# A change to a kernel

A Trainium2 kernel in Tile. Each change is traced through the code before it is run; then its result is given, and at the end why.

## The inputs

From the reference program:

~~~python
D_MODEL = 1024
BATCH = 1
SEQ = 2048
DEPTH = 1
D_MIX = D_MODEL
D_SSM = D_MIX // 2
D_CONV = D_MIX - D_SSM
SSM_GROUP = 16
N_SSM_GROUPS = D_SSM // SSM_GROUP
SSM_STATE = 64
CONV_HEAD_DIM = 64
N_CONV_HEADS = D_CONV // CONV_HEAD_DIM
CONV_WIDTH = 3
D_IN_PROJ = D_SSM + 3 * D_CONV
D_FF = 4 * D_MODEL
RMS_EPS = 1e-6
DT_MIN = 1e-3
DT_MAX = 1e-1
kernel_name = "hymba_s5_shortconv_sandwich_block"
_first_inputs = setup_inputs
_narrow_inputs = setup_inputs
~~~

The reference program's inputs, by name, type and shape:

~~~text
x: float32 [1, 2048, 1024]
g_pre_mix: float32 [1, 1024]
w_in: float32 [1, 1024, 2048]
lam_re: float32 [1, 32, 64]
lam_im: float32 [1, 32, 64]
log_dt: float32 [1, 32]
b_re: float32 [1, 32, 64, 16]
b_im: float32 [1, 32, 64, 16]
c_re: float32 [1, 32, 16, 64]
c_im: float32 [1, 32, 16, 64]
d_skip: float32 [1, 32, 16]
w_glu: float32 [1, 512, 512]
conv_w: float32 [1, 3, 512]
g_ssm_out: float32 [1, 512]
g_conv_out: float32 [1, 512]
w_out: float32 [1, 1024, 1024]
g_post_mix: float32 [1, 1024]
g_pre_mlp: float32 [1, 1024]
w_up: float32 [1, 1024, 4096]
w_down: float32 [1, 4096, 1024]
g_post_mlp: float32 [1, 1024]
~~~

## The kernel

This version passes the check below. Parts that the changes do not touch are left out, as marked.

~~~python
import math
from contextlib import ExitStack
import concourse.bass as bass
import concourse.tile as tile
from concourse import mybir
from concourse._compat import with_exitstack
from concourse.masks import make_identity
F32 = mybir.dt.float32
F32R = mybir.dt.float32r
BF16 = mybir.dt.bfloat16
I32 = mybir.dt.int32
AF = mybir.ActivationFunctionType
ALU = mybir.AluOpType
PSUM = bass.MemoryType.PSUM
DRAM = bass.MemoryType.DRAM
P = 128
D = 1024
L = 2048
DM = 512
NG = 32
NS = 64
GH = 16
DFF = 4096
EPS = 1e-6
TC = 8
NCH = L // TC
BLK = 512
HALF = 1024
CB = BLK // TC
MAGIC = 1.5 * 2.0**23
# ... lines 31 to 33 left out
EXP_C = [1.0 / math.factorial(k) for k in range(1, 8)]
SIN_C = [(-1.0) ** k / math.factorial(2 * k + 1) for k in range(1, 7)]
COS_C = [(-1.0) ** k / math.factorial(2 * k) for k in range(1, 8)]
# ... lines 37 to 40 left out
TWO_PI_BELOW = 6.283185
GELU_A = 1.0 / 0.044715
GELU_S = 2.0 * math.sqrt(2.0 / math.pi) * 0.044715
@with_exitstack
def block_kernel(
# ... lines 46 to 50 left out
    w_cv: bass.AP,
    w_glu: bass.AP,
    w_out: bass.AP,
    w_up: bass.AP,
    w_down: bass.AP,
    lam_re: bass.AP,
# ... lines 57 to 68 left out
    g_pre_mlp: bass.AP,
    g_post_mlp: bass.AP,
    out: bass.AP,
):
    nc = tc.nc
    V, A, G, T = nc.vector, nc.scalar, nc.gpsimd, nc.tensor
    def mm3(ps, lhs, rhs, start, stop):
        (lh, ll), (rh, rl) = lhs, rhs
        T.matmul(ps, lh, rh, start=start, stop=False)
        T.matmul(ps, lh, rl, start=False, stop=False)
        T.matmul(ps, ll, rh, start=False, stop=stop)
    ctx.enter_context(tc.manual_schedule(engines={mybir.EngineType.PE, mybir.EngineType.Pool}))
    const = ctx.enter_context(tc.tile_pool(name="const", bufs=1))
    dram = ctx.enter_context(tc.tile_pool(name="dram", bufs=1, space=DRAM))
    ident = const.tile([P, P], F32, name="ident")
    make_identity(nc, ident)
    ones = const.tile([P, P], F32, name="ones")
    G.memset(ones, 1.0)
    nhalf = const.tile([P, 8], F32, name="nhalf")
    G.memset(nhalf, -0.5)
    gpm = const.tile([P, 8], F32, name="gpm")
    nc.sync.dma_start(out=gpm, in_=g_pre_mix)
    rho = const.tile([P, 16], F32, name="rho")
    s2 = const.tile([P, 16], F32, name="s2")
    ztail = const.tile([P, 4, 2], F32, name="ztail")
    G.memset(ztail, 0.0)
    u_d = [dram.tile([8, P, NCH], F32, name=f"u_d{q}") for q in range(4)]
    y_d = [dram.tile([8, P, NCH], F32, name=f"y_d{q}") for q in range(4)]
    yc_d = [dram.tile([P, L], F32, name=f"yc_d{i}") for i in range(4)]
    x1_d = [dram.tile([P, D], F32, name=f"x1_d{t}") for t in range(16)]
    def rstd(dst, src, n, inv, tmp):
        G.tensor_scalar(tmp[:, :n], src, inv, EPS, op0=ALU.mult, op1=ALU.add)
        G.tensor_tensor(dst, tmp[:, :n], nhalf[:, :n], op=ALU.pow)
    pa = ExitStack()
    prm = pa.enter_context(tc.tile_pool(name="prm", bufs=1, reuse_waits="tile"))
    ssm = pa.enter_context(tc.tile_pool(name="ssm", bufs=1, reuse_waits="tile"))
    act = pa.enter_context(tc.tile_pool(name="act", bufs=1, reuse_waits="tile"))
    psA = pa.enter_context(tc.tile_pool(name="psA", bufs=1, space=PSUM))
    def ps_tile(tag, shape=(P, BLK)):
        return psA.tile(list(shape), F32, name=tag, bufs={"mm": 4, "S": 1, "Y": 1, "pr": 2}[tag])
    def wrk():
        return act.tile([P, BLK], F32, name="wrk", bufs=6)
    def raw_tile():
        return act.tile([P, BLK], F32, name="raw", bufs=6)
    xt_v = xt.rearrange("(k p) t -> p k t", p=P)
    xb = {}
    rb = act.tile([P, 4, BLK], F32, name="rb", bufs=1)
    sqa = {}
    def load_x_k(blk, k, sums):
        raw = raw_tile()
        nc.sync.dma_start(out=raw, in_=xt_v[:, k, blk * BLK:(blk + 1) * BLK])
        h = act.tile([P, BLK], F32R, name="xh", bufs=16)
        l = act.tile([P, BLK], F32R, name="xl", bufs=16)
        A.activation(h, raw, AF.Copy, scale=gpm[:, k:k + 1])
        V.scalar_tensor_tensor(l, raw, gpm[:, k:k + 1], h.bitcast(F32), op0=ALU.mult, op1=ALU.subtract)
        xb.setdefault(blk, {})[k] = (h, l)
        if sums:
            if k == 0:
                sqa[blk] = wrk()
                A.activation(sqa[blk], raw, AF.Square)
            else:
                s = wrk()
                A.activation(s, raw, AF.Square)
                V.tensor_tensor(sqa[blk], sqa[blk], s, op=ALU.add)
    def split(dst_h, dst_l, raw, eng):
        A.activation(dst_h, raw, AF.Copy)
        eng.tensor_tensor(dst_l, raw, dst_h.bitcast(F32), op=ALU.subtract)
    def load_w(src, eng):
        raw = raw_tile()
        nc.sync.dma_start(out=raw, in_=src)
        h = act.tile([P, DM], F32R, name="wh", bufs=8)
        l = act.tile([P, DM], F32R, name="wl", bufs=8)
        split(h, l, raw, eng)
        return h, l
    def load_cv(ct):
        a, b = (load_w(w_cv[ct][:, j, :], V) for j in range(2))
        return [(w[0][:, P * k:P * k + P], w[1][:, P * k:P * k + P]) for w in (a, b) for k in range(4)]
    def proj(ps, w, blk):
        for k in range(8):
            mm3(ps, w[k], xb[blk][k], k == 0, k == 7)
    pss = {}
    def rho_ss(blk):
        p = ps_tile("pr", (P, 4))
        for t in range(4):
            T.matmul(p[:, t:t + 1], sqa[blk][:, t * P:(t + 1) * P], ones[:, 0:1], start=True, stop=True)
        tmp = act.tile([P, 4], F32, name="rtmp", bufs=2)
        V.tensor_scalar(tmp, p, 1.0 / D, EPS, op0=ALU.mult, op1=ALU.add)
        G.tensor_tensor(rho[:, 4 * blk:4 * blk + 4], tmp, nhalf[:, :4], op=ALU.pow)
    def rho_bc(blk):
        p = ps_tile("pr")
        for t in range(4):
            dg = act.tile([P, P], F32, name="dg", bufs=2)
            G.tensor_scalar(dg, ident, rho[:, 4 * blk + t:4 * blk + t + 1], 1.0, op0=ALU.mult, op1=ALU.mult)
            T.matmul(p[:, t * P:(t + 1) * P], ones, dg, start=True, stop=True)
        A.activation(rb[:, blk, :], p, AF.Copy)
    def u_out(q, blk, ps):
        ut = wrk().rearrange("p (s c) -> p s c", s=8)
        V.tensor_tensor(ut, ps.rearrange("p (c s) -> p s c", s=8),
                        rb[:, blk, :].rearrange("p (c s) -> p s c", s=8), op=ALU.mult)
        nc.sync.dma_start(out=u_d[q][:, :, blk * CB:(blk + 1) * CB].rearrange("s p c -> p s c"), in_=ut)
    def t16(name, n=16):
        return prm.tile([P, n], F32, name=name)
    _tmp = [0]
    def tmp16():
        _tmp[0] += 1
        return prm.tile([P, 16], F32, name="ptmp", bufs=10)
    def vexp(dst, src, scale=1.0):
        xs = tmp16()
        V.tensor_scalar(xs, src, scale, 88.7, op0=ALU.mult, op1=ALU.min)
        V.tensor_scalar(xs, xs, -88.0, None, op0=ALU.max)
        k = tmp16()
        V.tensor_scalar(k, xs, 1.0 / math.log(2.0), MAGIC, op0=ALU.mult, op1=ALU.add)
        V.tensor_scalar(k, k, MAGIC, 127.0, op0=ALU.subtract, op1=ALU.min)
        r = tmp16()
        V.scalar_tensor_tensor(r, k, -LN2_HI, xs, op0=ALU.mult, op1=ALU.add)
        V.scalar_tensor_tensor(r, k, -LN2_LO, r, op0=ALU.mult, op1=ALU.add)
        q = tmp16()
        V.tensor_scalar(q, r, EXP_C[6], None, op0=ALU.mult)
        for i in range(5, -1, -1):
            V.scalar_tensor_tensor(q, q, EXP_C[i], r, op0=ALU.add, op1=ALU.mult)
        ki = prm.tile([P, 16], I32, name="ki", bufs=2)
        V.tensor_scalar(ki, k, 127.0, float(2**23), op0=ALU.add, op1=ALU.mult)
        V.scalar_tensor_tensor(dst, q, 1.0, ki.bitcast(F32), op0=ALU.add, op1=ALU.mult)
    pm = {}
    def ssm_params():
        ld = lambda ap, n: cl(ap, n)
        def cl(ap, name, shape=(P, 16)):
            t = prm.tile(list(shape), F32, name=name)
            nc.sync.dma_start(out=t, in_=ap)
            return t
# ... lines 199 to 209 left out
        V.tensor_tensor(lrdt, lr, dt, op=ALU.mult)
        w = t16("w")
        V.tensor_tensor(w, li, dt, op=ALU.mult)
# ... lines 213 to 219 left out
        V.tensor_tensor(wl, w, wh, op=ALU.subtract)
        t1 = t16("t1")
        V.tensor_scalar(t1, wh, INV_C1, None, op0=ALU.mult)
        n1 = tmp16()
        V.tensor_scalar(n1, t1, MAGIC, MAGIC, op0=ALU.add, op1=ALU.subtract)
        f1 = t16("f1")
        V.tensor_tensor(f1, t1, n1, op=ALU.subtract)
        e = t16("e")
        V.tensor_scalar(e, w, INV_C3, None, op0=ALU.mult)
        V.scalar_tensor_tensor(e, wl, INV_C2, e, op0=ALU.mult, op1=ALU.add)
        V.scalar_tensor_tensor(e, wh, INV_C2, e, op0=ALU.mult, op1=ALU.add)
        V.scalar_tensor_tensor(e, wl, INV_C1, e, op0=ALU.mult, op1=ALU.add)
        al = t16("al")
        n2 = tmp16()
        V.tensor_tensor(al, f1, e, op=ALU.add)
        V.tensor_scalar(n2, al, MAGIC, MAGIC, op0=ALU.add, op1=ALU.subtract)
        V.tensor_tensor(f1, f1, n2, op=ALU.subtract)
        V.tensor_tensor(al, f1, e, op=ALU.add)
        h = t16("h")
        V.tensor_scalar(h, al, math.pi, None, op0=ALU.mult)
        z = t16("z")
        V.tensor_tensor(z, h, h, op=ALU.mult)
        sp = tmp16()
        V.tensor_scalar(sp, z, SIN_C[5], None, op0=ALU.mult)
# ... lines 244 to 246 left out
        V.scalar_tensor_tensor(sh, sp, 1.0, h, op0=ALU.add, op1=ALU.mult)
        cp = tmp16()
        V.tensor_scalar(cp, z, COS_C[6], None, op0=ALU.mult)
# ... lines 250 to 252 left out
        V.scalar_tensor_tensor(sn, cp, 1.0, sh, op0=ALU.add, op1=ALU.mult)
        V.tensor_scalar(sn, sn, 2.0, None, op0=ALU.mult)
        cs = t16("cs")
        V.tensor_tensor(cs, sh, sh, op=ALU.mult)
        V.tensor_scalar(cs, cs, -2.0, 1.0, op0=ALU.mult, op1=ALU.add)
        pr = prm.tile([P, 16, 9], F32, name="powr")
        pi = prm.tile([P, 16, 9], F32, name="powi")
# ... lines 260 to 263 left out
        for m in (1, 2, 4):
# ... lines 265 to 268 left out
            ta = prm.tile([P, 16, 4], F32, name="ta")
            tb = prm.tile([P, 16, 4], F32, name="tb")
# ... lines 271 to 273 left out
            ta = prm.tile([P, 16, 4], F32, name="ta")
            tb = prm.tile([P, 16, 4], F32, name="tb")
# ... lines 276 to 280 left out
        V.tensor_tensor(den, lr, lr, op=ALU.mult)
        V.tensor_tensor(d2, li, li, op=ALU.mult)
        V.tensor_tensor(den, den, d2, op=ALU.add)
# ... lines 284 to 291 left out
        V.tensor_tensor(ta_, nr, lr, op=ALU.mult)
        V.tensor_tensor(tb_, ni, li, op=ALU.mult)
        V.tensor_tensor(ta_, ta_, tb_, op=ALU.add)
        V.tensor_tensor(cr_, ta_, den, op=ALU.mult)
        tc_ = tmp16()
        td_ = tmp16()
        V.tensor_tensor(tc_, ni, lr, op=ALU.mult)
        V.tensor_tensor(td_, nr, li, op=ALU.mult)
        V.tensor_tensor(tc_, tc_, td_, op=ALU.subtract)
        V.tensor_tensor(ci_, tc_, den, op=ALU.mult)
        Bbr = prm.tile([P, 16, GH], F32, name="bbr")
        Bbi = prm.tile([P, 16, GH], F32, name="bbi")
        crb = cr_.unsqueeze(2).to_broadcast([P, 16, GH])
        cib = ci_.unsqueeze(2).to_broadcast([P, 16, GH])
        tA = ssm.tile([P, 16, GH], F32, name="tA", tag="big", bufs=7)
        tB = ssm.tile([P, 16, GH], F32, name="tB", tag="big", bufs=7)
        G.tensor_tensor(tA, Br, crb, op=ALU.mult)
        G.tensor_tensor(tB, Bi, cib, op=ALU.mult)
        G.tensor_tensor(Bbr, tA, tB, op=ALU.subtract)
        G.tensor_tensor(tA, Bi, crb, op=ALU.mult)
        G.tensor_tensor(tB, Br, cib, op=ALU.mult)
        G.tensor_tensor(Bbi, tA, tB, op=ALU.add)
        yield
        wr = prm.tile([P, 16, 8], F32, name="pwr")
        wi = prm.tile([P, 16, 8], F32, name="pwi")
# ... lines 317 to 319 left out
        pn = prm.tile([P, 16, 9], F32, name="pown")
        G.tensor_scalar(pn, pr, -1.0, 0.0, op0=ALU.mult, op1=ALU.add)
        fpad = []
        for i in range(4):
            fpad.append([prm.tile([P, 2, 9, GH], F32, name=f"F{i}{r}") for r in range(2)])
# ... lines 325 to 330 left out
        V.tensor_scalar(f8, f1, 8.0, None, op0=ALU.mult)
        V.tensor_scalar(n8, f8, MAGIC, MAGIC, op0=ALU.add, op1=ALU.subtract)
        V.tensor_tensor(f8, f8, n8, op=ALU.subtract)
        V.tensor_scalar(q1, f8, MAGIC14, MAGIC14, op0=ALU.add, op1=ALU.subtract)
        V.tensor_tensor(q2, f8, q1, op=ALU.subtract)
        V.scalar_tensor_tensor(q2, e, 8.0, q2, op0=ALU.mult, op1=ALU.add)
        io = prm.tile([P, 32], F32, name="iota")
# ... lines 338 to 342 left out
        ang = ssm.tile([P, 16, 32], F32, name="ang", tag="big", bufs=7)
        ang2 = ssm.tile([P, 16, 32], F32, name="ang2", tag="big", bufs=7)
        ang3 = ssm.tile([P, 16, 32], F32, name="ang3", tag="big", bufs=7)
        V.tensor_tensor(ang, iob, q1.unsqueeze(2).to_broadcast([P, 16, 32]), op=ALU.mult)
        V.tensor_tensor(ang2, iob, q2.unsqueeze(2).to_broadcast([P, 16, 32]), op=ALU.mult)
        V.tensor_tensor(ang3, ang, ang2, op=ALU.add)
        V.tensor_scalar(ang3, ang3, MAGIC, MAGIC, op0=ALU.add, op1=ALU.subtract)
        V.tensor_tensor(ang, ang, ang3, op=ALU.subtract)
        V.tensor_tensor(ang, ang, ang2, op=ALU.add)
        V.tensor_scalar(ang, ang, 0.5, -0.5, op0=ALU.min, op1=ALU.max)
        rs_ = prm.tile([P, 16, 32], F32, name="rots")
        rc_ = prm.tile([P, 16, 32], F32, name="rotc")
        A.activation(rs_, ang, AF.Sin, scale=TWO_PI_BELOW)
        A.activation(ang2, ang, AF.Abs)
        hpi = prm.tile([P, 1], F32, name="hpi")
        G.memset(hpi, math.pi / 2)
        A.activation(rc_, ang2, AF.Sin, scale=-TWO_PI_BELOW, bias=hpi)
        toep = []
        for i in range(2):
            t = prm.tile([P, 4, P], F32, name=f"toep{i}")
# ... lines 363 to 366 left out
    def cmul(eng, dst, ar, ai, br, bi, shape, tag, an=None, parts=((0, P),)):
        def tmp():
            return ssm.tile(list(shape), F32, name=tag, bufs=2)
        a, b = tmp(), tmp()
        eng.tensor_tensor(a, ar, br, op=ALU.mult)
        eng.tensor_tensor(b, ai, bi, op=ALU.mult)
        for i, (p0, p1) in enumerate(parts):
            eng.tensor_tensor(dst(0, i), a[p0:p1], b[p0:p1], op=ALU.subtract)
        a, b = tmp(), tmp()
        eng.tensor_tensor(a, ar if an is None else an, bi, op=ALU.mult)
        eng.tensor_tensor(b, ai, br, op=ALU.mult)
        for i, (p0, p1) in enumerate(parts):
# ... lines 379 to 381 left out
    def prep_v(j):
        sh = [P, 8, GH]
        g = [ssm.tile(sh, F32, name=f"G{i}", bufs=2) for i in range(2)]
        cmul(G, lambda r, i: g[r],
             pm["wr"][:, j, :].unsqueeze(2).to_broadcast(sh),
             pm["wi"][:, j, :].unsqueeze(2).to_broadcast(sh),
             pm["Bbr"][:, j, :].unsqueeze(1).to_broadcast(sh),
             pm["Bbi"][:, j, :].unsqueeze(1).to_broadcast(sh), sh, "gtmp")
        Gt[j] = g
        sh = [P, 9, GH]
        f = pm["F"][j % 4]
        bc = lambda t: t[:, j, :].unsqueeze(2).to_broadcast(sh)
        cmul(G, lambda r, a: f[r][64 * a:64 * a + 64, a, :, :], bc(pm["pr"]), bc(pm["pi"]),
             pm["Cr"][:, j, :].unsqueeze(1).to_broadcast(sh),
             pm["Ci"][:, j, :].unsqueeze(1).to_broadcast(sh), sh, "ftmp", an=bc(pm["pn"]),
             parts=((0, 64), (64, P)))
        Ft[j] = f
    def prep_pe(p):
        for j in (2 * p, 2 * p + 1):
# ... lines 401 to 403 left out
            W = ssm.tile([P, 2, P], F32, name="W", bufs=4)
# ... lines 405 to 412 left out
        Ksb = ssm.tile([GH, 4, P], F32, name="Ksb", bufs=1)
# ... lines 414 to 421 left out
    def load_u(p):
        U = ssm.tile([P, 4, NCH], F32, name="U", bufs=2)
        q, g0 = p // 2, 4 * (p % 2)
        uv = u_d[q].rearrange("s (g h) c -> g s h c", h=GH)
        for g in range(4):
            nc.sync.dma_start(out=U[:, g, :], in_=uv[g0 + g])
        Ut[p] = U
    def rotation(j):
        sh = [P, 16, 16]
        t = [ssm.tile(sh, F32, name=f"rot{i}", bufs=2) for i in range(2)]
        lo = lambda n: pm[n][:, j, 0:16].unsqueeze(1).to_broadcast(sh)
        hi = lambda n: pm[n][:, j, 16:32].unsqueeze(2).to_broadcast(sh)
        cmul(G, lambda r, i: t[r], hi("rc"), hi("rs"), lo("rc"), lo("rs"), sh, "rtmp_")
        rot[j] = t
    def big():
        return ssm.tile([P, 2, NCH], F32, name="big", bufs=7)
    def ssm_s(j):
        U, W = Ut[j // 2], Wt[j]
        S = ps_tile("S", (P, 2, NCH))
        for r in range(2):
            for a in range(2):
                T.matmul(S[64 * a:64 * a + 64, r, :], W[:, r, 64 * a:64 * a + 64],
                         U[:, 2 * (j % 2) + a, :], start=True, stop=True)
        cs, sn = (t.rearrange("p a b -> p (a b)").unsqueeze(1).to_broadcast([P, 2, NCH]) for t in rot[j])
        tC, tS = big(), big()
        V.tensor_tensor(tC, S, cs, op=ALU.mult)
        V.tensor_tensor(tS, S, sn, op=ALU.mult)
        zi = big()
        V.tensor_tensor(zi[:, 0, :], tC[:, 0, :], tS[:, 1, :], op=ALU.add)
        V.tensor_tensor(zi[:, 1, :], tC[:, 1, :], tS[:, 0, :], op=ALU.subtract)
        zs = big()
        for r in range(2):
# ... lines 454 to 456 left out
        V.tensor_tensor(tC, zs, cs, op=ALU.mult)
        V.tensor_tensor(tS, zs, sn, op=ALU.mult)
        X = big()
        V.tensor_tensor(X[:, 0, :], tC[:, 0, :], tS[:, 1, :], op=ALU.subtract)
        V.tensor_tensor(X[:, 1, :], tS[:, 0, :], tC[:, 1, :], op=ALU.add)
        Xs[j] = X
    def ssm_y(j):
        U, toep, X = Ut[j // 2], Tp[j // 2], Xs[j]
        Y = ps_tile("Y", (P, 2, NCH))
        for a in range(2):
            g = 2 * (j % 2) + a
            T.matmul(Y[:, a, :], toep[:, g, :], U[:, g, :], start=True, stop=False)
            for r in range(2):
                T.matmul(Y[:, a, 1:], Ft[j][r][:, a, 1:9, :].rearrange("p k h -> p (k h)"),
                         X[:, r, 0:NCH - 1], start=False, stop=r == 1)
        s = big()
        A.activation(s, Y, AF.Square)
        V.scalar_tensor_tensor(s, s, GELU_A, Y, op0=ALU.add, op1=ALU.mult)
        A.activation(s, s, AF.Sigmoid, scale=GELU_S)
        V.tensor_tensor(s, Y, s, op=ALU.mult)
        q, g0 = j // 4, 2 * (j % 4)
        yv = y_d[q].rearrange("s (g h) c -> g s h c", h=GH)
        for a in range(2):
            nc.sync.dma_start(out=yv[g0 + a], in_=s[:, a, :])
    wu = []
    for k in range(8):
        load_x_k(2, k, True)
        wu.append(load_w(w_u[k * P:(k + 1) * P, :], V if k % 2 else G))
    def u_block(blk, kmajor, tags, hooks=()):
        pss = [ps_tile(t) for t in tags]
        wq = lambda k, q: tuple(w[:, q * P:(q + 1) * P] for w in wu[k])
        if kmajor:
            for k in range(8):
                for q in range(4):
                    mm3(pss[q], wq(k, q), xb[blk][k], k == 0, k == 7)
            for q in range(4):
                u_out(q, blk, pss[q])
        else:
            for q in range(4):
                for k in range(8):
                    mm3(pss[q], wq(k, q), xb[blk][k], k == 0, k == 7)
                if q < len(hooks):
                    hooks[q]()
                u_out(q, blk, pss[q])
    mm4 = ["mm"] * 4
    for k in range(8):
        load_x_k(3, k, True)
    ps2 = [ps_tile("mm") for _ in range(4)]
    for k in range(8):
        for q in range(4):
            mm3(ps2[q], tuple(w[:, q * P:(q + 1) * P] for w in wu[k]), xb[2][k], k == 0, k == 7)
    rho_ss(2)
    ps3 = [ps_tile("S"), ps_tile("Y"), ps_tile("mm"), ps_tile("mm")]
    def u3(q):
        for k in range(8):
            mm3(ps3[q], tuple(w[:, q * P:(q + 1) * P] for w in wu[k]), xb[3][k], k == 0, k == 7)
    u3(0)
    rho_bc(2)
# ... lines 515 to 517 left out
    for k in range(8):
        load_x_k(0, k, True)
    u3(1)
    rho_bc(3)
# ... lines 522 to 528 left out
    cw = const.tile([P, 3, 4], F32, name="cw")
    nc.sync.dma_start(out=cw, in_=conv_w)
    for k in range(8):
        load_x_k(1, k, True)
    rho_ss(0)
    def hook_b0():
        rho_bc(0)
        rho_ss(1)
    u_block(0, False, mm4, [hook_b0, lambda: rho_bc(1)])
    next(params, None)
    prep_v(0)
# ... lines 540 to 542 left out
    def load_chunk(n):
        i = n % 4
        for g, t in enumerate((i, 8 + i, 4 + i)):
            cvw[n, g] = load_cv(t)
    u_block(1, True, mm4)
    load_chunk(0)
    prep_pe(0)
    load_u(0)
    rotation(0)
    prep_v(2)
    prep_v(3)
    rotation(1)
    events = {}
    for j in range(16):
        g = 1 + round(2.6 * j)
        events.setdefault(g, []).append(("S", j))
        events.setdefault(g + 3, []).insert(0, ("Y", j))
        if j % 2 == 0 and j:
            events.setdefault(max(0, g - 4), []).append(("P", j // 2))
    def hook(g):
        for kind, j in events.get(g, ()):
            if kind == "P":
                prep_pe(j)
                load_u(j)
            elif kind == "S":
                ssm_s(j)
                if j + 2 < 16:
                    rotation(j + 2)
                    if j % 2 == 0 and j + 4 < 16:
                        pass
            else:
                ssm_y(j)
                if j + 4 < 16:
                    prep_v(j + 4)
    g = 0
    for n in range(8):
        hf, i = divmod(n, 4)
        for b in range(2):
            blk = 2 * hf + b
            r2 = act.tile([P, BLK], F32, name="r2", bufs=2)
            A.activation(r2, rb[:, blk, :], AF.Square)
            ps = ps_tile("mm")
            proj(ps, cvw[n, 0], blk)
            hp = wrk()
            V.tensor_tensor(hp, ps, r2, op=ALU.mult)
            hook(g)
            ps = ps_tile("mm")
            proj(ps, cvw[n, 1], blk)
            zz = act.tile([P, BLK + 2], F32, name="zz", bufs=2)
            G.tensor_copy(zz[:, 0:2], ztail[:, i, :])
            V.tensor_tensor(zz[:, 2:], ps, hp, op=ALU.mult)
            G.tensor_copy(ztail[:, i, :], zz[:, BLK:BLK + 2])
            c = wrk()
            A.activation(c, zz[:, 2:], AF.Copy, scale=cw[:, 2, i:i + 1])
            V.scalar_tensor_tensor(c, zz[:, 1:BLK + 1], cw[:, 1, i:i + 1], c, op0=ALU.mult, op1=ALU.add)
            V.scalar_tensor_tensor(c, zz[:, 0:BLK], cw[:, 0, i:i + 1], c, op0=ALU.mult, op1=ALU.add)
            hook(g + 1)
            ps = ps_tile("mm")
            proj(ps, cvw[n, 2], blk)
            yt = wrk()
            V.tensor_tensor(yt, ps, c, op=ALU.mult)
            nc.sync.dma_start(out=yc_d[i][:, blk * BLK:(blk + 1) * BLK], in_=yt)
            hook(g + 2)
            g += 3
            if b == 0 and n + 1 < 8:
                load_chunk(n + 1)
            if n == 3:
                for k in range(8):
                    load_x_k(2 + b, k, False)
    for gg in sorted(events):
        if gg >= g:
            hook(gg)
    pa.close()
    pb = ExitStack()
    sb = pb.enter_context(tc.tile_pool(name="sb", bufs=1, reuse_waits="tile"))
    psB = pb.enter_context(tc.tile_pool(name="psB", bufs=1, space=PSUM))
    def pst(tag, shape=(P, BLK)):
        return psB.tile(list(shape), F32, name=tag, bufs={"A": 4, "B": 2, "C": 2}[tag])
    def b8(dt=F32R):
        return sb.tile([P, 4, 512], dt, name="b8", bufs=18)
    def h2(dt=F32R):
        return sb.tile([P, 512], dt, name="h2", bufs=8)
    def s2k():
        return sb.tile([P, 512], F32, name="s2k", bufs=10)
    def r4():
        return sb.tile([P, D], F32, name="r4", bufs=4)
    gss = sb.tile([P, 4], F32, name="gss")
    gcv = sb.tile([P, 4], F32, name="gcv")
    gml = sb.tile([P, 8], F32, name="gml")
    nc.sync.dma_start(out=gss, in_=g_ssm)
    nc.sync.dma_start(out=gcv, in_=g_conv)
    nc.sync.dma_start(out=gml, in_=g_pre_mlp)
    def split2(h, l, src, eng):
        raw = s2k()
        nc.sync.dma_start(out=raw, in_=src)
        split(h, l, raw, eng)
    yr, yhl, mh, mc, sqs = {}, {}, {}, {}, {}
    def yprep(blk):
        if blk % 2 == 1:
            a, b = b8(), b8()
            hl = [(a[:, q, :], b[:, q, :]) for q in range(4)]
        else:
            hl = [(h2(), h2()) for q in range(4)]
        for q in range(4):
            r = s2k().rearrange("p (s c) -> p s c", s=8)
            nc.sync.dma_start(out=r, in_=y_d[q][:, :, blk * CB:(blk + 1) * CB].rearrange("s p c -> p s c"))
            nat = lambda t: t.rearrange("p (c s) -> p s c", s=8)
            h, l = hl[q]
            A.activation(nat(h), r, AF.Copy)
            V.tensor_tensor(nat(l), r, nat(h.bitcast(F32)), op=ALU.subtract)
            yr[blk, q] = r
        yhl[blk] = hl
    def sumsq(blk, br, i, src):
        if i == 0:
            sqs[blk, br] = s2k()
            A.activation(sqs[blk, br], src, AF.Square)
        else:
            t = s2k()
            A.activation(t, src, AF.Square)
            G.tensor_tensor(sqs[blk, br], sqs[blk, br], t, op=ALU.add)
    def cprep(blk):
        h, l = b8(), b8()
        mc[blk] = (h, l)
        for i in range(4):
            yc = s2k()
            nc.sync.dma_start(out=yc, in_=yc_d[i][:, blk * BLK:(blk + 1) * BLK])
            A.activation(h[:, i, :], yc, AF.Copy, scale=gcv[:, i:i + 1])
            V.scalar_tensor_tensor(l[:, i, :], yc, gcv[:, i:i + 1], h[:, i, :].bitcast(F32),
                                   op0=ALU.mult, op1=ALU.subtract)
            sumsq(blk, 1, i, yc)
    def glu(blk):
        h, l = b8(), b8()
        mh[blk] = (h, l)
        for m in range(4):
            ps = pst("B")
            for k in range(4):
                mm3(ps, (gluh[:, k, m * P:(m + 1) * P], glul[:, k, m * P:(m + 1) * P]),
                    yhl[blk][k], k == 0, k == 3)
            sg = s2k()
            A.activation(sg, ps, AF.Sigmoid)
            V.tensor_tensor(sg.rearrange("p (c s) -> p c s", s=8),
                            yr[blk, m].rearrange("p s c -> p c s"),
                            sg.rearrange("p (c s) -> p c s", s=8), op=ALU.mult)
            A.activation(h[:, m, :], sg, AF.Copy, scale=gss[:, m:m + 1])
            V.scalar_tensor_tensor(l[:, m, :], sg, gss[:, m:m + 1], h[:, m, :].bitcast(F32),
                                   op0=ALU.mult, op1=ALU.subtract)
            sumsq(blk, 0, m, sg)
    wo = []
    def load_wo():
        for k in range(8):
            t = b8()
            for dh in range(2):
                split2(t[:, 2 * dh, :], t[:, 2 * dh + 1, :], w_out[k * P:(k + 1) * P, dh * 512:dh * 512 + 512], V)
            wo.append(t)
    rrs = {}
    def norms(blk):
        pq = pst("C", (P, 8))
        for br in range(2):
            for t in range(4):
                c = 4 * br + t
                T.matmul(pq[:, c:c + 1], sqs[blk, br][:, t * P:(t + 1) * P], ones[:, 0:1], start=True, stop=True)
        rr = sb.tile([P, 8], F32, name="rr", bufs=2)
        tmp = sb.tile([P, 8], F32, name="rt", bufs=2)
        sr = sb.tile([P, 8], F32, name="sr", bufs=2)
        V.tensor_copy(sr, pq)
        rh = rho[:, 4 * blk:4 * blk + 4]
        for _ in range(2):
            V.tensor_tensor(sr[:, 4:8], sr[:, 4:8], rh, op=ALU.mult)
        rstd(rr, sr, 8, 1.0 / DM, tmp)
        V.tensor_tensor(rr[:, 4:8], rr[:, 4:8], rh, op=ALU.mult)
        rrs[blk] = rr
    def junk():
        return sb.tile([P, D], BF16, name="junk", bufs=1)
    def wout(blk):
        norms(blk)
        rr = rrs[blk]
        for t in range(4):
            tt = 4 * blk + t
            xx = r4()
            nc.sync.dma_start(out=xx, in_=x[tt * P:(tt + 1) * P, :])
            o = r4()
            for dh in range(2):
                sl = slice(dh * 512, dh * 512 + 512)
                p2, p1 = pst("A"), pst("A")
                for pp, m, k0 in ((p2, mc[blk], 4), (p1, mh[blk], 0)):
                    for k in range(4):
                        mm3(pp, tuple(w[:, k, t * P:(t + 1) * P] for w in m),
                            (wo[k0 + k][:, 2 * dh, :], wo[k0 + k][:, 2 * dh + 1, :]), k == 0, k == 3)
                step()
                A.activation(o[:, sl], p2, AF.Copy, scale=rr[:, 4 + t:5 + t])
                V.scalar_tensor_tensor(o[:, sl], p1, rr[:, t:t + 1], o[:, sl], op0=ALU.mult, op1=ALU.add)
            s1 = sb.tile([P, 4], F32, name="s1", bufs=2)
            A.activation(junk(), o, AF.Square, accum_out=s1[:, 0:1])
            rstd(s1[:, 1:2], s1[:, 0:1], 1, 1.0 / D, s1[:, 2:3])
            V.scalar_tensor_tensor(o, o, s1[:, 1:2], gpo, op0=ALU.mult, op1=ALU.mult)
            G.tensor_tensor(xx, xx, o, op=ALU.add)
            nc.sync.dma_start(out=x1_d[tt], in_=xx)
            s3 = sb.tile([P, 4], F32, name="s3", bufs=2)
            A.activation(junk(), xx, AF.Square, accum_out=s3[:, 0:1])
            V.tensor_scalar(s3[:, 1:2], s3[:, 0:1], 1.0 / D, EPS, op0=ALU.mult, op1=ALU.add)
            V.reciprocal(s2[:, tt:tt + 1], s3[:, 1:2])
    hx = {}
    pending = []
    def step(n=1):
        for _ in range(n):
            while pending:
                if next(pending[0], 0) is None:
                    break
                pending.pop(0)
    def prep_h(blk, kh):
        xs = []
        for t in range(4):
            xx = s2k()
            nc.sync.dma_start(out=xx, in_=x1_d[4 * blk + t][:, kh * 512:kh * 512 + 512])
            xs.append(xx)
        hh, hl = b8(), b8()
        for k in range(4):
            pt = pst("C")
            for t in range(4):
                T.transpose(pt[:, t * P:(t + 1) * P], xs[t][:, k * P:(k + 1) * P], ident)
            gk = gml[:, 4 * kh + k:4 * kh + k + 1]
            A.activation(hh[:, k, :], pt, AF.Copy, scale=gk)
            V.scalar_tensor_tensor(hl[:, k, :], pt, gk, hh[:, k, :].bitcast(F32), op0=ALU.mult, op1=ALU.subtract)
            hx[blk, 4 * kh + k] = (hh[:, k, :], hl[:, k, :])
            yield
    yprep(0)
    gluh, glul = b8(), b8()
    for k in range(4):
        split2(gluh[:, k, :], glul[:, k, :], w_glu[k * P:(k + 1) * P, :], V)
    cprep(0)
    gpo = sb.tile([P, D], F32, name="gp", bufs=1)
    nc.sync.dma_start(out=gpo, in_=g_post_mix.partition_broadcast(P))
    load_wo()
    glu(0)
    yprep(1)
    glu(1)
    yprep(2)
    wout(0)
    cprep(1)
    glu(2)
    yprep(3)
    wout(1)
    cprep(2)
    glu(3)
    wout(2)
    cprep(3)
    pending += [prep_h(0, 0), prep_h(0, 1)]
    wout(3)
    gpl = sb.tile([P, D], F32, name="gp", bufs=1)
    nc.sync.dma_start(out=gpl, in_=g_post_mlp.partition_broadcast(P))
    def load_wm(src):
        t = b8()
        for j in range(2):
            split2(t[:, 2 * j, :], t[:, 2 * j + 1, :], src[:, j * 512:j * 512 + 512], G)
        return t
    upw = {}
    def load_up(f):
        for i in range(2):
            ct = 2 * (f % NF) + i
            upw[f, i] = load_wm(w_up[ct].rearrange("p a b -> p (a b)"))
    NF = DFF // 256
    load_up(0)
    hid = {}
    def up(f, b, blk):
        for i in range(2):
            w = upw[f, i]
            ps = pst("B")
            for k in range(8):
                sl = slice((k % 4) * P, (k % 4) * P + P)
                mm3(ps, (w[:, 2 * (k // 4), sl], w[:, 2 * (k // 4) + 1, sl]), hx[blk, k], k == 0, k == 7)
            r = s2k()
            A.activation(r, ps, AF.Relu)
            s = s2k()
            V.tensor_tensor(s, ps, r, op=ALU.mult)
            h, l = h2(), h2()
            split(h, l, s, V)
            hid[b, i] = (h, l)
            yield
    def down(t, f, dn, acc):
        b, tl = divmod(t, 4)
        for dh in range(2):
            sl = slice(dh * 512, dh * 512 + 512)
            ps = pst("A")
            for i in range(2):
                h, l = hid[b, i]
                tsl = slice(tl * P, tl * P + P)
                mm3(ps, (h[:, tsl], l[:, tsl]), (dn[i][:, 2 * dh, :], dn[i][:, 2 * dh + 1, :]), i == 0, i == 1)
            step()
            if f == 0:
                A.activation(acc[t][:, sl], ps, AF.Copy)
            else:
                V.tensor_tensor(acc[t][:, sl], ps, acc[t][:, sl], op=ALU.add)
    def finish(tt, a, last):
        xx = r4()
        nc.sync.dma_start(out=xx, in_=x1_d[tt])
        s1 = sb.tile([P, 8], F32, name="f1", bufs=2)
        A.activation(junk(), a, AF.Square, accum_out=s1[:, 0:1])
        sc = s2[:, tt:tt + 1]
        V.tensor_tensor(s1[:, 1:2], s1[:, 0:1], sc, op=ALU.mult)
        V.tensor_tensor(s1[:, 1:2], s1[:, 1:2], sc, op=ALU.mult)
        rstd(s1[:, 2:3], s1[:, 1:2], 1, 1.0 / D, s1[:, 3:4])
        V.tensor_tensor(s1[:, 4:5], s1[:, 2:3], sc, op=ALU.mult)
        for c in range(2) if last else (slice(0, D),):
            sl = slice(c * 512, c * 512 + 512) if last else c
            V.scalar_tensor_tensor(a[:, sl], a[:, sl], s1[:, 4:5], gpl[:, sl], op0=ALU.mult, op1=ALU.mult)
            (V if last and c else G).tensor_tensor(xx[:, sl], xx[:, sl], a[:, sl], op=ALU.add)
            nc.sync.dma_start(out=out[tt * P:(tt + 1) * P, sl], in_=xx[:, sl])
    for hf in range(2):
        acc2 = [b8(F32) for _ in range(4)]
        acc = [a.rearrange("p a b -> p (a b)")[:, D * j:D * j + D] for a in acc2 for j in range(2)]
        dn = {}
        def pre(f):
            dn[f] = [load_wm(w_down[(2 * f + i) * P:(2 * f + i + 1) * P, :]) for i in range(2)]
        def ups(f, b):
            for _ in up(hf * NF + f, b, 2 * hf + b):
                pass
        def downs(f, ts):
            for t in ts:
                down(t, f, dn[f], acc)
                if f == NF - 1:
                    finish(8 * hf + t, acc[t], hf == 1)
        for f in range(NF):
            if f == 0 and hf == 0:
                pre(f)
                ups(f, 0)
                pending += [prep_h(1, 0), prep_h(1, 1)]
                step(2)
                downs(f, range(4))
                ups(f, 1)
                load_up(1)
                downs(f, range(4, 8))
            elif f == NF - 2 and hf == 1:
                pre(f)
                ups(f, 0)
                ups(f, 1)
                load_up(hf * NF + f + 1)
                downs(f, range(4))
                pre(f + 1)
# ... lines 881 to 885 left out
            elif f < NF - 1 or hf == 0:
# ... lines 887 to 889 left out
                if f == NF - 1:
                    pending += [prep_h(2 + b, kh) for b in range(2) for kh in range(2)]
                load_up(hf * NF + f + 1)
                downs(f, range(8))
    pb.close()
_ORDER = ["x", "xt", "w_u", "w_cv", "w_glu", "w_out", "w_up", "w_down", "lam_re", "lam_im", "log_dt", "b_re", "b_im",
          "c_re", "c_im", "d_skip", "g_pre_mix", "g_ssm", "g_conv", "conv_w", "g_post_mix", "g_pre_mlp",
          "g_post_mlp"]
def _layout(inputs):
    import numpy as np
    v = {k: np.asarray(a)[0] for k, a in inputs.items()}
    ap = lambda a: a.reshape(16, 2, NS, *a.shape[2:]).transpose(1, 2, 0, *range(3, a.ndim + 1)).reshape(P, 16, *a.shape[2:])
    col = lambda a, n: a.reshape(n, P).T
    coltile = lambda w: w.reshape(8, P, -1, P).transpose(2, 1, 0, 3)
    o = {
        "x": v["x"],
        "xt": v["x"].T,
        "w_u": v["w_in"][:, :DM],
        "w_cv": coltile(v["w_in"][:, DM:]).reshape(12, P, 2, DM),
        "w_glu": v["w_glu"],
        "w_out": v["w_out"],
        "w_up": coltile(v["w_up"]).reshape(32, P, 2, DM),
        "w_down": v["w_down"],
        "lam_re": ap(v["lam_re"]),
# ... lines 914 to 929 left out
def kernel(**inputs):
# ... lines 931 to 935 left out
    for name in _ORDER:
        a = laid[name]
        arrays[f"in_{name}_dram"] = a
        args.append(nc.dram_tensor(f"in_{name}_dram", a.shape, mybir.dt.from_np(a.dtype), kind="ExternalInput").ap())
    args.append(nc.dram_tensor("out_dram", (L, D), F32, kind="ExternalOutput").ap())
# ... lines 941 to 945 left out
~~~

## The check

Each version is built for the chip and then run in the instruction-level simulator with its race detector on. The run must end, and the outputs must be finite and agree with the reference within bounds. A version can fail by a data race, a semaphore race, a deadlock, NaN or inf, wrong values, a read of memory that it has not written, or a refusal by the build. The simulator fills memory that was never written with NaN and refuses most reads of bytes that still belong to an earlier tile. Tile gives a tile its slot at its first write; tiles of one tag take their slots in the order in which the code first writes them, while other ready work may be reordered; a deadlock over slots is found when the kernel is built. The race detector takes semaphore waits and drains, with what follows from them, as order. Queue order serves between TensorE's matmuls and transposes, except in the row-tile case below; on another engine it does not order a compute instruction's write after an earlier compute instruction's read, whatever the distance. It also counts as data races, when nothing orders them, two engines on one PSUM bank and 32-partition quadrant, reads included; two matmuls from different row tiles of one tiling mode into one bank and quadrant; and two Pool instructions in which different Q7 cores both read or both write the same 16 partitions, the cores being counted from each operand's start partition. A wait on an engine's compute instruction covers its earlier compute instructions. Most reads of SBUF or PSUM bytes last written under another tensor's name are refused, padding included.

## Change 1, to the kernel above

~~~diff
--- before.py
+++ after.py
@@ -100,9 +100,10 @@
         G.tensor_scalar(tmp[:, :n], src, inv, EPS, op0=ALU.mult, op1=ALU.add)
         G.tensor_tensor(dst, tmp[:, :n], nhalf[:, :n], op=ALU.pow)
     pa = ExitStack()
-    prm = pa.enter_context(tc.tile_pool(name="prm", bufs=1, reuse_waits="tile"))
-    ssm = pa.enter_context(tc.tile_pool(name="ssm", bufs=1, reuse_waits="tile"))
-    act = pa.enter_context(tc.tile_pool(name="act", bufs=1, reuse_waits="tile"))
+    pl = ExitStack()
+    prm = pl.enter_context(tc.tile_pool(name="prm", bufs=1, reuse_waits="tile"))
+    ssm = pl.enter_context(tc.tile_pool(name="ssm", bufs=1, reuse_waits="tile"))
+    act = pa.enter_context(tc.tile_pool(name="act", bufs=1, side="right", reuse_waits="tile"))
     psA = pa.enter_context(tc.tile_pool(name="psA", bufs=1, space=PSUM))
     def ps_tile(tag, shape=(P, BLK)):
         return psA.tile(list(shape), F32, name=tag, bufs={"mm": 4, "S": 1, "Y": 1, "pr": 2}[tag])
@@ -123,13 +124,16 @@
         V.scalar_tensor_tensor(l, raw, gpm[:, k:k + 1], h.bitcast(F32), op0=ALU.mult, op1=ALU.subtract)
         xb.setdefault(blk, {})[k] = (h, l)
         if sums:
-            if k == 0:
-                sqa[blk] = wrk()
-                A.activation(sqa[blk], raw, AF.Square)
-            else:
-                s = wrk()
-                A.activation(s, raw, AF.Square)
-                V.tensor_tensor(sqa[blk], sqa[blk], s, op=ALU.add)
+            sum_x_k(blk, k, raw)
+        return raw
+    def sum_x_k(blk, k, raw):
+        if k == 0:
+            sqa[blk] = wrk()
+            A.activation(sqa[blk], raw, AF.Square)
+        else:
+            s = wrk()
+            A.activation(s, raw, AF.Square)
+            V.tensor_tensor(sqa[blk], sqa[blk], s, op=ALU.add)
     def split(dst_h, dst_l, raw, eng):
         A.activation(dst_h, raw, AF.Copy)
         eng.tensor_tensor(dst_l, raw, dst_h.bitcast(F32), op=ALU.subtract)
@@ -480,8 +484,9 @@
             nc.sync.dma_start(out=yv[g0 + a], in_=s[:, a, :])
     wu = []
     for k in range(8):
-        load_x_k(2, k, True)
+        raw = load_x_k(2, k, False)
         wu.append(load_w(w_u[k * P:(k + 1) * P, :], V if k % 2 else G))
+        sum_x_k(2, k, raw)
     def u_block(blk, kmajor, tags, hooks=()):
         pss = [ps_tile(t) for t in tags]
         wq = lambda k, q: tuple(w[:, q * P:(q + 1) * P] for w in wu[k])
@@ -552,6 +557,44 @@
     prep_v(2)
     prep_v(3)
     rotation(1)
+    pb = ExitStack()
+    sb = {}
+    def open_left():
+        sb["L"] = pb.enter_context(tc.tile_pool(name="sbl", bufs=1, reuse_waits="tile"))
+    def open_right():
+        sb["R"] = pb.enter_context(tc.tile_pool(name="sbr", bufs=1, side="right", reuse_waits="tile"))
+    def c8():
+        return sb["L"].tile([P, 4, 512], F32R, name="c8", bufs=4)
+    def b8(dt=F32R):
+        return sb["R"].tile([P, 4, 512], dt, name="b8", bufs=14)
+    def h2(dt=F32R):
+        return sb["L"].tile([P, 512], dt, name="h2", bufs=8)
+    def s2k():
+        return sb["L"].tile([P, 512], F32, name="s2k", bufs=10)
+    def r4():
+        return sb["R"].tile([P, D], F32, name="r4", bufs=4)
+    def small(name, n, bufs=2):
+        return sb["R"].tile([P, n], F32, name=name, bufs=bufs)
+    def split2(h, l, src, eng):
+        raw = s2k()
+        nc.sync.dma_start(out=raw, in_=src)
+        split(h, l, raw, eng)
+    yr, yhl, mh, mc, sqs = {}, {}, {}, {}, {}
+    def yprep(blk):
+        if blk % 2 == 1:
+            a, b = c8(), c8()
+            hl = [(a[:, q, :], b[:, q, :]) for q in range(4)]
+        else:
+            hl = [(h2(), h2()) for q in range(4)]
+        for q in range(4):
+            r = s2k().rearrange("p (s c) -> p s c", s=8)
+            nc.sync.dma_start(out=r, in_=y_d[q][:, :, blk * CB:(blk + 1) * CB].rearrange("s p c -> p s c"))
+            nat = lambda t: t.rearrange("p (c s) -> p s c", s=8)
+            h, l = hl[q]
+            A.activation(nat(h), r, AF.Copy)
+            V.tensor_tensor(nat(l), r, nat(h.bitcast(F32)), op=ALU.subtract)
+            yr[blk, q] = r
+        yhl[blk] = hl
     events = {}
     for j in range(16):
         g = 1 + round(2.6 * j)
@@ -579,6 +622,14 @@
         hf, i = divmod(n, 4)
         for b in range(2):
             blk = 2 * hf + b
+            if g == 45:
+                pl.close()
+                open_left()
+                yprep(0)
+                gluh, glul = c8(), c8()
+                for k in range(4):
+                    split2(gluh[:, k, :], glul[:, k, :], w_glu[k * P:(k + 1) * P, :], V)
+                yprep(1)
             r2 = act.tile([P, BLK], F32, name="r2", bufs=2)
             A.activation(r2, rb[:, blk, :], AF.Square)
             ps = ps_tile("mm")
@@ -609,57 +660,25 @@
             if n == 3:
                 for k in range(8):
                     load_x_k(2 + b, k, False)
-    for gg in sorted(events):
-        if gg >= g:
-            hook(gg)
     pa.close()
-    pb = ExitStack()
-    sb = pb.enter_context(tc.tile_pool(name="sb", bufs=1, reuse_waits="tile"))
+    open_right()
     psB = pb.enter_context(tc.tile_pool(name="psB", bufs=1, space=PSUM))
     def pst(tag, shape=(P, BLK)):
         return psB.tile(list(shape), F32, name=tag, bufs={"A": 4, "B": 2, "C": 2}[tag])
-    def b8(dt=F32R):
-        return sb.tile([P, 4, 512], dt, name="b8", bufs=18)
-    def h2(dt=F32R):
-        return sb.tile([P, 512], dt, name="h2", bufs=8)
-    def s2k():
-        return sb.tile([P, 512], F32, name="s2k", bufs=10)
-    def r4():
-        return sb.tile([P, D], F32, name="r4", bufs=4)
-    gss = sb.tile([P, 4], F32, name="gss")
-    gcv = sb.tile([P, 4], F32, name="gcv")
-    gml = sb.tile([P, 8], F32, name="gml")
+    gss = small("gss", 4, 1)
+    gcv = small("gcv", 4, 1)
+    gml = small("gml", 8, 1)
     nc.sync.dma_start(out=gss, in_=g_ssm)
     nc.sync.dma_start(out=gcv, in_=g_conv)
     nc.sync.dma_start(out=gml, in_=g_pre_mlp)
-    def split2(h, l, src, eng):
-        raw = s2k()
-        nc.sync.dma_start(out=raw, in_=src)
-        split(h, l, raw, eng)
-    yr, yhl, mh, mc, sqs = {}, {}, {}, {}, {}
-    def yprep(blk):
-        if blk % 2 == 1:
-            a, b = b8(), b8()
-            hl = [(a[:, q, :], b[:, q, :]) for q in range(4)]
-        else:
-            hl = [(h2(), h2()) for q in range(4)]
-        for q in range(4):
-            r = s2k().rearrange("p (s c) -> p s c", s=8)
-            nc.sync.dma_start(out=r, in_=y_d[q][:, :, blk * CB:(blk + 1) * CB].rearrange("s p c -> p s c"))
-            nat = lambda t: t.rearrange("p (c s) -> p s c", s=8)
-            h, l = hl[q]
-            A.activation(nat(h), r, AF.Copy)
-            V.tensor_tensor(nat(l), r, nat(h.bitcast(F32)), op=ALU.subtract)
-            yr[blk, q] = r
-        yhl[blk] = hl
-    def sumsq(blk, br, i, src):
+    def sumsq(blk, br, i, src, eng):
         if i == 0:
             sqs[blk, br] = s2k()
             A.activation(sqs[blk, br], src, AF.Square)
         else:
             t = s2k()
             A.activation(t, src, AF.Square)
-            G.tensor_tensor(sqs[blk, br], sqs[blk, br], t, op=ALU.add)
+            eng.tensor_tensor(sqs[blk, br], sqs[blk, br], t, op=ALU.add)
     def cprep(blk):
         h, l = b8(), b8()
         mc[blk] = (h, l)
@@ -669,7 +688,7 @@
             A.activation(h[:, i, :], yc, AF.Copy, scale=gcv[:, i:i + 1])
             V.scalar_tensor_tensor(l[:, i, :], yc, gcv[:, i:i + 1], h[:, i, :].bitcast(F32),
                                    op0=ALU.mult, op1=ALU.subtract)
-            sumsq(blk, 1, i, yc)
+            sumsq(blk, 1, i, yc, V)
     def glu(blk):
         h, l = b8(), b8()
         mh[blk] = (h, l)
@@ -686,7 +705,7 @@
             A.activation(h[:, m, :], sg, AF.Copy, scale=gss[:, m:m + 1])
             V.scalar_tensor_tensor(l[:, m, :], sg, gss[:, m:m + 1], h[:, m, :].bitcast(F32),
                                    op0=ALU.mult, op1=ALU.subtract)
-            sumsq(blk, 0, m, sg)
+            sumsq(blk, 0, m, sg, G)
     wo = []
     def load_wo():
         for k in range(8):
@@ -701,9 +720,9 @@
             for t in range(4):
                 c = 4 * br + t
                 T.matmul(pq[:, c:c + 1], sqs[blk, br][:, t * P:(t + 1) * P], ones[:, 0:1], start=True, stop=True)
-        rr = sb.tile([P, 8], F32, name="rr", bufs=2)
-        tmp = sb.tile([P, 8], F32, name="rt", bufs=2)
-        sr = sb.tile([P, 8], F32, name="sr", bufs=2)
+        rr = small("rr", 8)
+        tmp = small("rt", 8)
+        sr = small("sr", 8)
         V.tensor_copy(sr, pq)
         rh = rho[:, 4 * blk:4 * blk + 4]
         for _ in range(2):
@@ -712,32 +731,37 @@
         V.tensor_tensor(rr[:, 4:8], rr[:, 4:8], rh, op=ALU.mult)
         rrs[blk] = rr
     def junk():
-        return sb.tile([P, D], BF16, name="junk", bufs=1)
+        return sb["R"].tile([P, D], BF16, name="junk", bufs=1)
     def wout(blk):
-        norms(blk)
-        rr = rrs[blk]
         for t in range(4):
             tt = 4 * blk + t
             xx = r4()
             nc.sync.dma_start(out=xx, in_=x[tt * P:(tt + 1) * P, :])
             o = r4()
-            for dh in range(2):
-                sl = slice(dh * 512, dh * 512 + 512)
-                p2, p1 = pst("A"), pst("A")
-                for pp, m, k0 in ((p2, mc[blk], 4), (p1, mh[blk], 0)):
+            for br, m in ((0, mh[blk]), (1, mc[blk])):
+                for dh in range(2):
+                    sl = slice(dh * 512, dh * 512 + 512)
+                    ps = pst("A")
                     for k in range(4):
-                        mm3(pp, tuple(w[:, k, t * P:(t + 1) * P] for w in m),
-                            (wo[k0 + k][:, 2 * dh, :], wo[k0 + k][:, 2 * dh + 1, :]), k == 0, k == 3)
-                step()
-                A.activation(o[:, sl], p2, AF.Copy, scale=rr[:, 4 + t:5 + t])
-                V.scalar_tensor_tensor(o[:, sl], p1, rr[:, t:t + 1], o[:, sl], op0=ALU.mult, op1=ALU.add)
-            s1 = sb.tile([P, 4], F32, name="s1", bufs=2)
+                        w = wo[4 * br + k]
+                        mm3(ps, tuple(z[:, k, t * P:(t + 1) * P] for z in m),
+                            (w[:, 2 * dh, :], w[:, 2 * dh + 1, :]), k == 0, k == 3)
+                    if t == 0 and br == 0 and dh == 0:
+                        norms(blk)
+                    rr = rrs[blk]
+                    if br == 0:
+                        A.activation(o[:, sl], ps, AF.Copy, scale=rr[:, t:t + 1])
+                    else:
+                        step()
+                        V.scalar_tensor_tensor(o[:, sl], ps, rr[:, 4 + t:5 + t], o[:, sl],
+                                               op0=ALU.mult, op1=ALU.add)
+            s1 = small("s1", 4)
             A.activation(junk(), o, AF.Square, accum_out=s1[:, 0:1])
             rstd(s1[:, 1:2], s1[:, 0:1], 1, 1.0 / D, s1[:, 2:3])
             V.scalar_tensor_tensor(o, o, s1[:, 1:2], gpo, op0=ALU.mult, op1=ALU.mult)
             G.tensor_tensor(xx, xx, o, op=ALU.add)
             nc.sync.dma_start(out=x1_d[tt], in_=xx)
-            s3 = sb.tile([P, 4], F32, name="s3", bufs=2)
+            s3 = small("s3", 4)
             A.activation(junk(), xx, AF.Square, accum_out=s3[:, 0:1])
             V.tensor_scalar(s3[:, 1:2], s3[:, 0:1], 1.0 / D, EPS, op0=ALU.mult, op1=ALU.add)
             V.reciprocal(s2[:, tt:tt + 1], s3[:, 1:2])
@@ -755,7 +779,7 @@
             xx = s2k()
             nc.sync.dma_start(out=xx, in_=x1_d[4 * blk + t][:, kh * 512:kh * 512 + 512])
             xs.append(xx)
-        hh, hl = b8(), b8()
+        hh, hl = (c8(), c8()) if blk % 2 == 0 else (b8(), b8())
         for k in range(4):
             pt = pst("C")
             for t in range(4):
@@ -765,16 +789,11 @@
             V.scalar_tensor_tensor(hl[:, k, :], pt, gk, hh[:, k, :].bitcast(F32), op0=ALU.mult, op1=ALU.subtract)
             hx[blk, 4 * kh + k] = (hh[:, k, :], hl[:, k, :])
             yield
-    yprep(0)
-    gluh, glul = b8(), b8()
-    for k in range(4):
-        split2(gluh[:, k, :], glul[:, k, :], w_glu[k * P:(k + 1) * P, :], V)
     cprep(0)
-    gpo = sb.tile([P, D], F32, name="gp", bufs=1)
+    gpo = sb["R"].tile([P, D], F32, name="gp", bufs=1)
     nc.sync.dma_start(out=gpo, in_=g_post_mix.partition_broadcast(P))
     load_wo()
     glu(0)
-    yprep(1)
     glu(1)
     yprep(2)
     wout(0)
@@ -786,22 +805,22 @@
     glu(3)
     wout(2)
     cprep(3)
-    pending += [prep_h(0, 0), prep_h(0, 1)]
-    wout(3)
-    gpl = sb.tile([P, D], F32, name="gp", bufs=1)
-    nc.sync.dma_start(out=gpl, in_=g_post_mlp.partition_broadcast(P))
-    def load_wm(src):
+    def load_wm(src, eng=G):
         t = b8()
         for j in range(2):
-            split2(t[:, 2 * j, :], t[:, 2 * j + 1, :], src[:, j * 512:j * 512 + 512], G)
+            split2(t[:, 2 * j, :], t[:, 2 * j + 1, :], src[:, j * 512:j * 512 + 512], eng)
         return t
     upw = {}
-    def load_up(f):
+    def load_up(f, eng=G):
         for i in range(2):
             ct = 2 * (f % NF) + i
-            upw[f, i] = load_wm(w_up[ct].rearrange("p a b -> p (a b)"))
+            upw[f, i] = load_wm(w_up[ct].rearrange("p a b -> p (a b)"), eng)
     NF = DFF // 256
-    load_up(0)
+    pending += [prep_h(0, 0), prep_h(0, 1)]
+    load_up(0, V)
+    wout(3)
+    gpl = sb["R"].tile([P, D], F32, name="gp", bufs=1)
+    nc.sync.dma_start(out=gpl, in_=g_post_mlp.partition_broadcast(P))
     hid = {}
     def up(f, b, blk):
         for i in range(2):
@@ -835,7 +854,7 @@
     def finish(tt, a, last):
         xx = r4()
         nc.sync.dma_start(out=xx, in_=x1_d[tt])
-        s1 = sb.tile([P, 8], F32, name="f1", bufs=2)
+        s1 = small("f1", 8)
         A.activation(junk(), a, AF.Square, accum_out=s1[:, 0:1])
         sc = s2[:, tt:tt + 1]
         V.tensor_tensor(s1[:, 1:2], s1[:, 0:1], sc, op=ALU.mult)
@@ -866,7 +885,7 @@
                 pre(f)
                 ups(f, 0)
                 pending += [prep_h(1, 0), prep_h(1, 1)]
-                step(2)
+                step(4)
                 downs(f, range(4))
                 ups(f, 1)
                 load_up(1)
~~~

### Trace

1. Hunks in order.
 - Pools: `prm` and `ssm` move to the stack `pl`; `act` goes to `side="right"` under `pa`.
 - `load_x_k` returns `raw`; `sum_x_k` is split out (tags `wrk`, `raw`).
 - For block 2 the sums are now traced after `load_w`.
 - Definitions are hoisted: `sbl` on the left with `c8` (4 slots), `h2` (8), `s2k` (10); `sbr` on the right with `b8` (14), `r4`, and the small tiles.
 - At `g == 45`: `pl.close()`, `open_left()`, `yprep(0)`, the `w_glu` load, `yprep(1)`.
 - The trailing event loop is removed.
 - `sumsq` takes an engine: V in `cprep`, G in `glu`.
 - `wout` runs branch by branch, one `A` bank at a time, with `norms` after the first group.
 - `prep_h` uses `c8` for even blocks.
 - `load_up(0, V)` precedes `wout(3)`; `step(2)` becomes `step(4)`.

2. Does the removed event loop drop work? The last S event is at `1 + round(2.6 * 15)` = 40 and its Y event is at 43. The main loop calls hooks 0 to 47. No event has `gg >= 48`, so the removed loop had nothing to run.

3. Is `pl.close()` early for any reader of `prm` or `ssm`? `g == 45` is reached at n=7, b=1, since g rises by 3 per pass (0, 3, ..., 42, 45). `hook(43)` ran in the pass that began at 42, so `ssm_y(15)`, the last user of `toep`, `F`, `U` and `X`, is already traced. Later passes touch `act`, `psA` and `const` tiles in the printed lines. The DRAM writes of `y_d` are also all traced before `yprep(0)` reads them, so Tile has those dependencies to track.

4. Space while `sbl` and `act` are both open, in bytes per partition.
 - `act`: `wrk` 12288, `raw` 12288, `rb` 8192, `xh` 32768, `xl` 32768, `wh` 16384, `wl` 16384, `rtmp` 64, `dg` 1024, `r2` 4096, `zz` 2 × 2080 = 4160. Sum 140416.
 - `sbl`: `c8` 4 × 8192 = 32768, `h2` 16384, `s2k` 10 × 2048 = 20480. Sum 69632.
 - `const`: 512 + 512 + 32 + 32 + 64 + 64 + 32 + 64 = 1312.
 - Total 211360. The Trainium skill's SBUF page gives about 208 KiB usable on trn2, which is 212992. The printed tiles fit by about 1,500 bytes.

 In the later phase the big tiles are again 4 + 14 = 18, with the other tags unchanged, so that total does not grow.

5. The block 2 sum hunk: `raw` of x is held across `load_w`, which takes one more `raw`. Six slots cover the two live at once. `sqa[2]` and `s` take two of six `wrk` slots. The order of values added is the same. This one closes.

6. `c8` and `h2` at `g == 45`. `yprep(0)` is even, so it takes 8 `h2`, all of the slots. `gluh, glul` take 2 `c8`, and `yprep(1)` takes the other 2. All four `c8` and eight `h2` slots are filled, none exceeded.

7. `s2k` at `g == 45`, in first-write order.
 - `yprep(0)`: four `r`, stored by `yr[blk, q] = r`. Live: 4.
 - `w_glu`: four `raw`, each dead after `split`.
 - `yprep(1)`: four more `r`, stored in `yr[1, q]`. Slots 9 and 10 are free and the `w_glu` raws give slots back. Live after that: 8.

 What ends the life of `yr[0, m]`? Its last reader is in `glu(0)`: `yr[blk, m].rearrange("p s c -> p c s")` as an input of the V multiply. `yr[1, m]` ends in `glu(1)`. Both are traced after `cprep(0)`.

8. `cprep(0)` next, against 10 slots with 8 held.
 - i=0: `yc = s2k()`, DMA write: 9 live. `sumsq(blk, 1, 0, yc, V)` does `sqs[blk, br] = s2k()` and `A.activation(sqs[blk, br], src, AF.Square)`: 10 live. After this the first `yc` has no further reader and is released: 9 live. `sqs[0, 1]` is read by the adds for i = 1 to 3 and then by `norms(0)`, so it stays.
 - i=1: `yc = s2k()`: 10 live. Then `t = s2k()` and `A.activation(t, src, AF.Square)`: this needs an eleventh slot.

9. Can any of the ten slots be freed before that `t` is written?
 - The second `yc` is the input of the very activation that writes `t`, so its release depends on `t`.
 - `sqs[0, 1]` needs the add that reads `t`, then `norms(0)` inside `wout(0)`.
 - `yr[0, *]` needs `glu(0)`. There the V multiply reads `sg = s2k()`, a tile of the same tag first written later in the code than `t`. Tiles of one tag are first written in code order, so `sg` cannot take a slot ahead of `t`; and no slot is free for it anyway.
 - `yr[1, *]` needs `glu(1)`, later still, with its own `sg`.

 Every holder therefore waits on `t` or on a tile behind `t`, and `t` waits on a holder. Reordering other ready work does not help, since all ten holders are pinned by data dependence or tag order.

10. Is 10 consistent with the old code? There `yprep(1)` followed `glu(0)`. In the old `cprep(0)` the live set was four `yr`, one `sqs`, one `yc`, one `t`: 7 of 10. In the old `glu(0)` it was at most four `yr`, two `sqs`, `sg` and `t`: 8 of 10. Moving `yprep(1)` ahead of `cprep(0)` adds four, giving 11. The new `s2k` line still says `bufs=10`, so the count stands.

11. Remaining places, briefly.
 - The V add in `sumsq` has SBUF operands, legal on that engine.
 - In `wout`, `rr = rrs[blk]` follows `norms(blk)` on the first group, so it is defined before the first scale.
 - The branch order swaps which product is written by `A.activation` and which is added; the scale slices follow: `rr[:, t:t + 1]` with `mh`, `rr[:, 4 + t:5 + t]` with `mc`.
 - `step(4)` only advances `prep_h(1, 0)` further.

 None of these is reached before step 8.

12. Forecast: the space and lifetime questions close, while the `s2k` count does not. Slot assignment should find no way to place `t` for i=1 of `cprep(0)`: eight `yr` tiles, `sqs[0, 1]` and the current `yc` fill the tag, and their releases lie behind `t`. The cycle holds on every schedule and should be reported when the kernel is built, as a deadlock over slots.

Verdict before the run: it deadlocks (chance of passing: 3 in 100).

### Result

The version deadlocked.

~~~text
DeadlockException: Deadlock detected!
Tile B_4762 (needed by I-4763, InstMatmult from kernel.py::77) is waiting for a slot of tag 'B' (without tag= or offset=, a tile's tag is its name) of pool 'psB' (bufs=2); all of that tag's slots are held by B_4721, B_4741.
Tile gp_6506 (needed by I-6507, InstDMACopy from kernel.py::823) is waiting for a slot of tag 'gp' (without tag= or offset=, a tile's tag is its name) of pool 'sbr' (bufs=1); all of that tag's slots are held by gp_4645.
Tile s2k_4628 (needed by I-4629, InstActivation from kernel.py::680) is waiting for a slot of tag 's2k' (without tag= or offset=, a tile's tag is its name) of pool 'sbl' (bufs=10); all of that tag's slots are held by s2k_4460, s2k_4464, s2k_4468, s2k_4472, s2k_4496, s2k_4500, s2k_4504, s2k_4508, s2k_4622, s2k_4624.
If the tiles on a line above must be live at the same time, raise bufs= for their tag or give some of them another tag.
  line 960, in kernel: with tile.TileContext(nc) as tc:
~~~

## Trying a fix

Steps 8 and 9 found this fault: s2k_4628 is `t` for i=1 of `cprep(0)`; s2k_4460 to s2k_4508 are the eight `yr`, s2k_4622 is `sqs[0, 1]`, s2k_4624 is `yc`. The waits on B_4762 and gp_6506 follow. Taking the branch 1 sum out of `s2k` suffices.

~~~diff
--- before.py
+++ after.py
@@ -674,5 +674,5 @@
     def sumsq(blk, br, i, src, eng):
         if i == 0:
-            sqs[blk, br] = s2k()
+            sqs[blk, br] = small("sqc", 512, 1) if br else s2k()
             A.activation(sqs[blk, br], src, AF.Square)
         else:
~~~

`cprep(0)` now peaks at eight `yr`, `yc` and `t`: exactly 10; `glu(0)` stays at 9. One `sqc` slot serves, since `norms(blk)` reads each sum before the next `cprep` is traced. It adds 2048 bytes on the right only after `act` closes: about 210600 printed bytes of about 208 KiB, whereas an eleventh `s2k` slot would overrun beside `act`. The 14 `b8` and 4 `c8` slots recount as enough. A race hidden behind the deadlock remains the main risk. Chance of passing: 85 in 100.

The patched version passed the check.

The build, simulator and race detector accept the patched version, which was not run on a chip. The patch cures the fault and gives up no part of the change: `yprep(1)` stays early. It adds a wait: the single `sqc` slot makes the next block's first branch 1 sum wait for the reads in `norms`. The forecast's `b8` recount rests in part on the left-out lines 881 to 885 and 887 to 889; the pass bears it out, while the byte total stays a sum of printed tiles.

## Why change 1 failed

The deciding rule, from the statement of the check, is that tiles of one tag are first written in code order, so when every slot of a tag is held and every release depends on the tile that waits or on a later tile of that tag, no slot comes free. Before the change `yprep(1)` stood after `glu(0)`, so only four `yr` tiles were held during `cprep(0)`, whose first writes then needed 7 of 10 slots.

On a chip. The build stops while the instructions are being ordered, so no program exists and nothing reaches a chip.

The trace in hindsight. The trace's forecast was right. Steps 8 and 9 decided it, and they hold.

Step 10 gives "four `yr`, two `sqs`, `sg` and `t`: 8 of 10" as an upper bound; the bound holds, but those eight are never live together. In `glu(0)` the first `t` comes at m=1 and squares `sg` after the multiply by `yr[0, 1]`, so `yr[0, 0]` and `yr[0, 1]` have had their last read: that set needs two `yr`, two `sqs`, `sg` and `t`, 6. The total of 11 for the new `cprep(0)` is unaffected.

The space sum of step 4 covers printed tiles alone. The patched version leaves the pools of that phase as they were, and its build settles that doubt.

To carry over. When a prefetch is moved ahead of other users of its tag, count the tiles held until their last reader at each later first write, and check whether any release depends on a tile of that tag that comes later in code order.
